# A change to a kernel

A Trainium2 kernel in raw Bass. Each change is traced through the code before it is run; then its result is given, and at the end why.

## The inputs

From the reference program:

~~~python
D_MODEL = 1024
BATCH = 1
SEQ = 512
DEPTH = 2
N_MEM = 256
HEAD_DIM = 64
ROPE_DIM = HEAD_DIM // 4
ROPE_THETA = 500000.0
RMS_EPS = 1e-6
N_TOK_HEADS = 12
N_MEM_HEADS = 4
MIX_WIDTH = (N_TOK_HEADS + N_MEM_HEADS) * HEAD_DIM
MEM_Q = N_MEM_HEADS * HEAD_DIM
D_FF = ((8 * D_MODEL // 3 + 255) // 256) * 256
Q_BLOCK = 128
DSA_KV_RANK = 128
DSA_NOPE = HEAD_DIM - ROPE_DIM
IDX_HEADS = 8
IDX_DIM = 64
DSA_TOPK_MAX = 256
DSA_COLS = [N_TOK_HEADS * HEAD_DIM, DSA_KV_RANK, ROPE_DIM,
            IDX_HEADS * IDX_DIM, IDX_DIM, IDX_HEADS, MEM_Q]
NSA_GROUPS = 2
NSA_HPG = N_TOK_HEADS // NSA_GROUPS
CMP_LEN = 32
CMP_STRIDE = 16
CMP_HIDDEN = 128
SLC_LEN = 64
SLC_TOP_MAX = 16
WIN = 512
NSA_Q_BLOCK = 64
FORCE_SCORE = 1e9
NSA_KV = NSA_GROUPS * HEAD_DIM
NSA_COLS = [N_TOK_HEADS * HEAD_DIM, NSA_KV, NSA_KV, NSA_KV, NSA_KV, NSA_KV, NSA_KV,
            N_TOK_HEADS * 3, MEM_Q]
N_A = (DEPTH + 1) // 2
N_B = DEPTH // 2
N_MIXERS = 2
N_GLA_LAYERS = (DEPTH + 1) // 2
def setup_inputs(seed=0):
    out = dict(first_inputs(seed))
    for name, value in second_inputs(seed + 1).items():
        if name != "x":
            out[name + "_2"] = value
    return out
def setup_inputs(seed=0):
    import zlib
    import numpy as np
    out = dict(_drawn_inputs(seed))
    spreads = {}
    factors = {'mem_norm': 8.0,
     'dsa_ckv_norm': 4.453,
     'nsa_cmp_pos_k': 64.0,
     'gla_b_gate_up_2': 8.0,
     'swa_sinks_2': 8.0,
     'ffn_norm': 3.913,
     'nsa_cmp_pos_v': 5.606,
     'nsa_cmp_k_w1': 4.038,
     'nsa_cmp_k_w2': 3.84}
    for name, (base, spread) in spreads.items():
        noise = np.random.default_rng([zlib.crc32(name.encode()), seed]).standard_normal(out[name].shape)
        drawn = base * np.exp(spread * noise) if base else spread * noise
        out[name] = __import__('jax').numpy.asarray(drawn.astype(out[name].dtype))
    for name, factor in factors.items():
        out[name] = (out[name] * factor).astype(out[name].dtype)
    return out
~~~

## The kernel

This version passes the check below. Parts that the changes do not touch are left out, as marked.

~~~python
from contextlib import ExitStack
import numpy as np
import concourse.bass as bass
from concourse import mybir
F32 = mybir.dt.float32
F32R = mybir.dt.float32r
BF16 = mybir.dt.bfloat16
I32 = mybir.dt.int32
ALU = mybir.AluOpType
ACT = mybir.ActivationFunctionType
AX = mybir.AxisListType
P = 128
SEQ, D, N_MEM, DEPTH = 512, 1024, 256, 2
KT = D // P
TT = SEQ // P
HD, ROPE = 64, 16
TOK_HEADS, MEM_HEADS = 12, 4
RANK, IDX_HEADS, IDX_DIM, TOPK = 128, 8, 64, 128
D_FF, D_FF2 = 2816, 4096
FT = D_FF // P
# ... lines 21 to 33 left out
GAINS = ["attn0", "attn1", "ffn0", "ffn1", "final", "mem0", "mem1", "mixpre0", "mixpre1", "mixpost0",
# ... lines 35 to 42 left out
def plan():
    jobs = [("sum.attn0", 0), ("ckv", 1), ("kidx", 1), ("ckvsum", 0), ("qidx0", 1), ("ckvinv", 0), ("rope.kidx", 0),
# ... lines 45 to 51 left out
    for l in range(DEPTH):
        if l == 1:
# ... lines 54 to 57 left out
            jobs += [(f"rope.ks{g}", 0) for g in range(2)] + [(f"rope.kw{g}", 0) for g in range(2)]
            jobs += [("cmp_k", 0), ("cmp_v", 0)]
            jobs += [("q1.0", 1)]
            for j in range(1, 6):
                jobs += [(f"q1.{j}", 1), (f"rope.q1.{j - 1}", 0)]
            jobs += [("vsw.a", 0), ("vsw.b", 2), ("rope.q1.5", 0), ("gates", 1)]
# ... lines 64 to 70 stand in the diff
    jobs += [("glr", 1), ("gk0", 1), ("inv.x", 0)]
    jobs += [(f"gk{h}", 1) for h in range(1, 4)] + [(f"gq{h}", 1) for h in range(4)]
    for h in range(4):
        jobs += [(f"gz{h}", 0), (f"gv{h}.a", 0), (f"gv{h}.b", 2)]
    for stage, h in GLA_STAGES:
        jobs += {"gate": [(f"gg{h}", 1)], "scores": [(f"gket{h}", 0), (f"gatt{h}", 0), (f"gds{h}", 0)],
# ... lines 77 to 92 left out
JOB, CHUNK, SMALL = {}, {}, {}
_chunks = _small = 0
for _n, (_name, _c) in enumerate(JOBS):
    JOB[_name], CHUNK[_name], SMALL[_name] = _n, _chunks, _small
    _chunks += _c
# ... lines 98 to 113 stand in the diff
PER_PAIR = {n: 18 if n.startswith("nsa") else 8 for n, _ in UNITS}
STREAMS = [[("dsa", 6, 0), ("mem0", 1, 0), ("mem0", 1, 1)],
           [("nsa0", 3, 0), ("nsa1", 3, 0), ("mem1", 1, 0), ("mem1", 1, 1)],
# ... lines 117 to 152 left out
def program(nc, A):
    with ExitStack() as ctx:
        def sb(name, shape, dt=F32, where=ctx):
            return where.enter_context(nc.sbuf_tensor(name, shape, dt))
        def sem(name):
            return ctx.enter_context(nc.semaphore(name))
# ... lines 159 to 165 left out
        with layer0, ExitStack() as s:
            q_dsa = sb("q_dsa", [P, TOK_HEADS, SEQ], F32R, s)
            k_dsa = [sb(f"k_dsa_{part}", [P, SEQ], F32R, s) for part in ("hi", "lo")]
# ... lines 169 to 171 left out
            with ExitStack() as s2:
                q0 = sb("q0", [P, 6, SEQ], where=s2)
                ckv = sb("ckv", [P, SEQ], where=s2)
# ... lines 175 to 178 left out
                widx = sb("widx", [P, TT, IDX_HEADS], where=s2)
                score = sb("score", [P, 2, SEQ], where=s2)
                widx_f = score[:, 0, :]
# ... lines 182 to 187 stand in the diff
        with ExitStack() as s:
            q1 = sb("q1", [P, 6, SEQ], where=s)
            qmem1 = sb("qmem1", [P, 2, SEQ], where=s)
            k_nsa = [sb(f"k_nsa_{part}", [P, 4, SEQ], F32R, s) for part in ("hi", "lo")]
# ... lines 192 to 213 left out
        with ExitStack() as s:
# ... lines 215 to 221 left out
            with ExitStack() as s2:
                glr = sb("glr", [P, SEQ], where=s2)
# ... lines 224 to 239 left out
            k_swa = [sb(f"k_swa_{part}", [P, 2, SEQ], F32R, s) for part in ("hi", "lo")]
# ... lines 241 to 254 left out
        h_hi = sb("h_hi", [P, KT, SEQ], F32R)
        h_lo = sb("h_lo", [P, KT, SEQ], F32R)
        tmp = sb("tmp", [P, 2, SEQ])
        sq = sb("sq", [P, 2, SEQ])
        sqacc = sb("sqacc", [P, SEQ])
        diag = sb("diag", [P, SEQ])
        spare = sb("spare", [P, SEQ])
        w_raw = sb("w_raw", [P, RAW, KT * P])
# ... lines 263 to 271 left out
        ones = sb("ones", [P, P])
        eps = sb("eps", [P, 1])
# ... lines 274 to 287 left out
        root, inv_root = rinv[:, 0:TT], oscale[:, 0:TT]
# ... lines 289 to 293 left out
        bank = [ctx.enter_context(nc.psum_tensor(f"bank{b}", [P, SEQ], F32)) for b in range(8)]
        score_bank, probT_bank, o_bank = bank[2:4] + bank[0:2], bank[4:6], bank[6:8]
        def output_place(kind, u, g):
            if kind.startswith("swa"):
                return o_bank[g // TT % 2][:, HD * (u % TT):HD * (u % TT + 1)]
            return o_bank[g % 2][:, 0:HD]
# ... lines 300 to 305 stand in the diff
        cmp_in, gla_in = sem("cmp_in"), sem("gla_in")
        raw_loaded = [sem(f"raw_loaded{b}") for b in range(RAW)]
        hi_ready, lo_ready = sem("hi_ready"), sem("lo_ready")
        chunks_used = sem("chunks_used")
        small_done = sem("small_done")
        evacuated = [sem(f"evacuated{b}") for b in range(2)]
        consts_made = sem("consts_made")
        sq_done, sq_added = sem("sq_done"), sem("sq_added")
        h_made, h_rounded = sem("h_made"), sem("h_rounded")
        h_ready = [sem("h_ready_even"), sem("h_ready_odd")]
# ... lines 316 to 321 stand in the diff
        x_normed, m_scaled = sem("x_normed"), sem("m_scaled")
        x_added = [sem("x_added_even"), sem("x_added_odd")]
        ckv_normed, roped = sem("ckv_normed"), sem("roped")
# ... lines 325 to 335 left out
        cat_rounded = sem("cat_rounded")
# ... lines 337 to 344 left out
        def col(name, k=0):
            n = GAINS.index(name) * KT + k if name in GAINS else len(GAINS) * KT + EXTRA.index(name)
            return cols[:, n:n + 1]
# ... lines 348 to 356 left out
        def of(name):
            return bank[JOB[name] % 2]
# ... lines 359 to 388 left out
        def _(sp):
# ... lines 390 to 409 left out
        def _(pool):
# ... lines 411 to 425 left out
            def stage(hh, kind, pair, u, i):
# ... lines 427 to 439 left out
                q, head, _ = split_queries(kind)
# ... lines 441 to 456 left out
                        pool.wait_ge(scores_ready, UNIT0[kind] + pair * per + u + 1 + per * i)
                        stage(hh, *at(per))
# ... lines 459 to 465 stand in the diff
                    nc.gpsimd.tensor_tensor(x[:, k, :], x[:, k, :], tmp[:, k % 2, :], ALU.add).then_inc(x_added[1], 1)
                    if name in FOLLOWED and k >= 3:
                        rest_of_gained(k - 2)
                if name in FOLLOWED:
                    rest_of_gained(KT - 1)
            def rest_of_norm(name, hi, lo, n=SEQ):
                for k in range(1, KT, 2):
                    pool.wait_ge(h_rounded, KT * NORMS.index(name) + k + 1)
                    nc.gpsimd.tensor_tensor(lo[:, k, :], norm_tile(k)[:, 0:n], hi[:, k, :].bitcast(F32), ALU.subtract).then_inc(h_ready[1], 1)
# ... lines 475 to 509 left out
            for j in range(6):
                pool.wait_ge(q_rounded, 2 * j + 2)
                for hh, (part, hi, lo) in enumerate(both_heads("dsa", j, q0[:, j, :])):
                    if j or hh:
                        pool.wait_ge(q_split, 2 * j + hh)
                    else:
# ... lines 516 to 523 stand in the diff
                pool.wait_ge(q_split, heads)
                attention_stream(pool, passes, attention_begin, pair_of_heads)
                start = norms(start, names)
            rests(start, N_CHUNKS)
            add_normed("mlppost1")
        @block.tensor
        def _(pe):
            def bank_free(n, per=0, i=0):
                if per or n >= 2:
                    pe.wait_ge(evacuated[n % 2], n // 2 + per // 2 * i)
            def chunk_ready(t, per=0, i=0):
                pe.wait_ge(lo_ready, t + 1 + per * i)
            def three(out, w, xs, first, last, swap=False):
                (wh, wl), (xh, xl) = w, xs
                for n, (a, b) in enumerate(((wh, xh), (wh, xl), (wl, xh))):
                    if swap:
                        a, b = b, a
                    r = nc.tensor.matmul(out, a, b, start=first and n == 0, stop=last and n == 2)
                return r
            def after_norm(out, t, xs, norm):
                for k in range(KT):
                    wh, wl = slot(t, k)
                    rounded(norm, k)
                    nc.tensor.matmul(out, wh, xs[0][:, k, :], start=k == 0, stop=False)
                    nc.tensor.matmul(out, wl, xs[0][:, k, :], start=False, stop=False)
                for k in range(KT):
                    normed(norm, k)
                    r = nc.tensor.matmul(out, slot(t, k)[0], xs[1][:, k, :], start=False, stop=k == KT - 1)
                return r
            def slot(t, k, width=P):
                return (w_hi[:, t % RING, k * P:k * P + width], w_lo[:, t % RING, k * P:k * P + width])
            def column_tile(name, hs=(h_hi, h_lo), n=SEQ, last=True, norm=None, cat=None):
                t = CHUNK[name]
                bank_free(JOB[name])
                chunk_ready(t)
                for k in range(0 if norm else KT):
                    if cat == "gla":
                        pe.wait_ge(go_split, k + 1)
                    elif cat:
                        wait_evacuated(pe, f"{cat}.{k}")
                    r = three(of(name)[:, 0:n], slot(t, k), (hs[0][:, k, :], hs[1][:, k, :]), k == 0, last and k == KT - 1)
                if norm:
                    r = after_norm(of(name)[:, 0:n], t, hs, norm)
                if last:
                    r.then_inc(chunks_used, 1)
# ... lines 569 to 608 left out
            def inverse_roots(job, n=SEQ):
                job = inverse_of(job)
                bank_free(JOB[job])
                pe.wait_ge(diag_ready, INVERSES.index(job) + 1)
                nc.tensor.matmul(of(job)[:, 0:n], ones[:, :], diag[:, 0:n], start=True, stop=True).then_inc(small_done, 1)
            def sum_squares(name, n=SEQ):
                b = 9 * SUMS.index(name)
                pe.wait_ge(sq_added, b + 9)
                if name == "final":
                    pe.wait_ge(gained_sq_added, KT + 2)
                    bank_free(JOB["sum.final"])
                    for n, src in enumerate((sqacc, spare)):
                        for a in range(TT):
                            r = nc.tensor.matmul(of("sum.final")[:, n * TT + a:n * TT + a + 1], src[:, a * P:(a + 1) * P], ones[:, 0:1],
                                                 start=True, stop=True)
                    r.then_inc(small_done, 1)
# ... lines 625 to 630 stand in the diff
                wait_evacuated(pe, name)
                nc.tensor.matmul(of(job)[:, :], perm[:, :], rope_tile(name)[0], start=True, stop=True).then_inc(small_done, 1)
            def index_scores(qt):
# ... lines 634 to 640 left out
            def scores(kind, pair, u, i):
# ... lines 642 to 662 left out
                if kind == "dsa":
                    ks, mask = [k[:, 0:n] for k in k_dsa], dsa_mask[:, qt, 0:n]
                elif kind.startswith("swa"):
                    ks, mask = [k[:, l, kts[0] * P:(qt + 1) * P] for k in k_swa], masks_b[:, 2 * P - n:2 * P]
                else:
                    ks, mask = [k[:, 2 * (br - 1) + l, 0:n] for k in k_nsa], masks_b[:, P:2 * P]
# ... lines 669 to 672 left out
            def transposes(kind, pair, u, i):
                _, qt, br = attention_unit(kind, u)
# ... lines 675 to 727 left out
            def up(prefix, tiles, norm):
                n0, t0 = JOB[f"{prefix}.0"], CHUNK[f"{prefix}.0"]
                with pe.Fori(0, tiles // 4) as i:
                    for u in range(4):
                        bank_free(n0 + u, 4, i)
                        chunk_ready(t0 + u, 4, i)
                        out = bank[(n0 + u) % 2][:, :]
                        if u == 0:
                            r = after_norm(out, t0 + u, (h_hi, h_lo), norm)
                        else:
# ... lines 738 to 743 stand in the diff
                    for j in range(step):
                        bank_free(n0 + j, step, i)
                        for c in range(per_tile):
                            t = t0 + j * per_tile + c
                            chunk_ready(t, step * per_tile, i)
# ... lines 749 to 754 left out
                            r.then_inc(chunks_used, 1)
            pe.sem_inc(transposed, 2)
            pe.sem_inc(pv_done, 2)
# ... lines 758 to 763 left out
            column_tile("ckv", norm="attn0")
# ... lines 765 to 777 left out
            column_tile("qidx3")
            rope("qidx2")
            column_tile("widx")
# ... lines 781 to 814 left out
            for l in range(DEPTH):
                if l == 1:
                    for s_ in ("kc", "vc", "ks", "kw"):
                        for g in range(2):
                            column_tile(f"{s_}{g}", norm="attn1" if f"{s_}{g}" == "kc0" else None)
# ... lines 820 to 855 left out
                    pe.wait_ge(q_split, 24)
                    pe.wait_ge(k_split, 5)
# ... lines 858 to 866 stand in the diff
            column_tile("gk0")
            inverse_roots("inv.x")
            for h in range(1, 4):
                column_tile(f"gk{h}")
# ... lines 871 to 873 left out
            for h in range(4):
                bank_free(JOB[f"gz{h}"])
                wait_evacuated(pe, "glr")
                nc.tensor.matmul(of(f"gz{h}")[:, :], w_gate[:, h * P:(h + 1) * P], glr[0:16, :], start=True, stop=True).then_inc(small_done, 1)
# ... lines 878 to 920 left out
            for stage, h in GLA_STAGES:
# ... lines 922 to 930 left out
                elif stage == "norm":
                    inverse_roots(f"gosum{h}")
            for l in range(DEPTH):
                if l == 1:
# ... lines 935 to 946 stand in the diff
                    to_tokens("sv", diag)
                    for name in ("sk0", "sk1", "svT"):
# ... lines 949 to 963 left out
        def _(act):
# ... lines 965 to 970 left out
            def split_ahead(t):
                while following[0] <= min(t + AHEAD, N_CHUNKS - 1):
                    split(following[0])
                    following[0] += 1
# ... lines 975 to 987 left out
            def deviation(job, n=SEQ, scale=1.0):
                if job == "sum.final":
                    wait_evacuated(act, job)
                    nc.scalar.activation(rinv[:, 0:2 * TT], oscale[:, 0:2 * TT], ACT.Sqrt, bias=eps[:, 0:1]).then_inc(root_ready, 1)
                    return
                if job[4:] in ROOTED:
                    wait_evacuated(act, job)
                    nc.scalar.activation(root[:, :], inv_root[:, :], ACT.Sqrt).then_inc(root_ready, 1)
                    return
                product(job)
                nc.scalar.activation(root[:, 0:n // P], of(job)[:, 0:n // P], ACT.Sqrt, scale=scale, bias=eps[:, 0:1]).then_inc(evacuated[JOB[job] % 2], 1)
            def round_norm(name, hi, n=SEQ):
                for k in range(KT):
                    act.wait_ge(h_made, KT * NORMS.index(name) + k + 1)
                    nc.scalar.activation(hi[:, k, :], norm_tile(k)[:, 0:n], ACT.Copy).then_inc(h_rounded, 1)
            def round_gained(name, added):
                for k in range(KT):
                    act.wait_ge(x_added[k % 2], added + k // 2 + 1)
# ... lines 1006 to 1011 stand in the diff
                    n = (qt - 1) * IDX_HEADS + h
                    act.wait_ge(idx_ready, n + 1)
# ... lines 1014 to 1017 left out
                for h in range(IDX_HEADS):
# ... lines 1019 to 1024 left out
                    nc.scalar.activation(weighed[n % 2][:, 0:n_], relu_l[:, n % 2, 0:n_], ACT.Identity,
                                         scale=widx[:, qt, h:h + 1]).then_inc(idx_weighed, 1)
            def round_queries(kind, j, tile):
                for part, hi, _ in both_heads(kind, j, tile):
                    nc.scalar.activation(hi, part, ACT.Copy).then_inc(q_rounded, 1)
            def exponentials(kind, pair, u, i):
                _, qt, br = attention_unit(kind, u)
# ... lines 1032 to 1045 left out
            def move_transposed(kind, pair, u, i):
                _, qt, br = attention_unit(kind, u)
# ... lines 1048 to 1051 left out
                nc.scalar.activation(probT[:, g % 2, 0:n], probT_bank[g % 2][:, 0:n], ACT.Copy).then_inc(probT_ready[g % 2], 1)
# ... lines 1053 to 1058 left out
            def pair_of_heads(per, at):
                for u in range(per):
                    if at(u + 3):
                        exponentials(*at(u + 3))
# ... lines 1063 to 1072 stand in the diff
                with act.Fori(0, steps - over) as i:
                    body(i, lambda u: split(t0 + u + AHEAD, per, i))
                following[0] = t0 + per * (steps - over) + AHEAD
                if over:
# ... lines 1077 to 1092 stand in the diff
                t0, n0 = CHUNK[f"mup{l}{half}.0"], JOB[f"mup{l}{half}.0"]
                c0 = 2 * FT + HALF_FT * (2 * l + half)
                def body(i, ahead):
                    for f in range(4):
                        ahead(f)
                        act.wait_ge(chunks_used, t0 + f + 1 + 4 * i)
                        act.wait_ge(act_made, c0 + f - 1 + 4 * i)
                        nc.scalar.activation(sq[:, f % 2, :], bank[(n0 + f) % 2][:, :], ACT.Relu).then_inc(relu_done, 1)
                        act.wait_ge(act_made, c0 + f + 1 + 4 * i)
                        nc.scalar.activation(mact_hi[:, bass.ds(4 * i + f, 1), :].rearrange("p a n -> p (a n)"), tmp[:, f % 2, :], ACT.Copy).then_inc(act_rounded, 1)
                loop(t0, HALF_FT // 4, 4, body)
            def down(prefix, per_tile, step, name, src):
                t0, n0 = CHUNK[f"{prefix}.0"], JOB[f"{prefix}.0"]
                def body(i, ahead):
                    for j in range(step):
                        for c in range(per_tile):
                            ahead(j * per_tile + c)
                        act.wait_ge(evacuated[(n0 + j) % 2], (n0 + j) // 2 + 1 + step // 2 * i)
# ... lines 1111 to 1113 left out
                        if name == "final":
                            act.wait_ge(gained_sq_added, j + 1 + step * i)
                            nc.scalar.activation(tmp[:, j % 2, :], tile, ACT.Square,
                                                 scale=cols[:, bass.ds(GAINS.index("final") * KT + j + step * i, 1)]).then_inc(gained_sq_done, 1)
# ... lines 1118 to 1170 left out
            for l in range(DEPTH):
                if l == 1:
# ... lines 1173 to 1196 left out
                    for n in range(4):
                        act.wait_ge(roped, 13 + n)
                        nc.scalar.activation(k_nsa[0][:, n, :], k_raw[:, n, :], ACT.Copy).then_inc(k_rounded, 1)
# ... lines 1200 to 1211 left out
                    move("qmem1.0", qmem1[:, 0, :], scale=SCALE)
                    move("gatesT", gates[:, :, :], of("gatesT")[:, :].rearrange("p (a n) -> p a n", a=TT)[:, :, 0:3 * TOK_HEADS])
                    move("qmem1.1", qmem1[:, 1, :], scale=SCALE)
                    attention_stream(act, STREAMS[1], attention_begin, pair_of_heads)
                concat(f"cat{l}", l)
# ... lines 1217 to 1225 stand in the diff
            act.dma_start(w_gate[:, :], A["w_gate"]).then_inc(gla_in, 16)
            act.dma_start(gla_mask[:, :], A["gla_mask"]).then_inc(gla_in, 16)
            round_norm("mixpre0", h_hi)
            move("glr", glr[:, :])
# ... lines 1230 to 1233 left out
            for h in range(4):
# ... lines 1235 to 1237 left out
                nc.scalar.activation(g_ab[:, :], of(f"gz{h}")[:, :], ACT.Abs, bias=col(f"gla_b{h}")).then_inc(g_absed, 1)
                act.wait_ge(g_absed, h + 1)
                nc.scalar.activation(g_ab[:, :], g_ab[:, :], ACT.Exp, scale=-1.0).then_inc(act_step, 1)
                act.wait_ge(act_step, 2 + h)
                nc.scalar.activation(g_ab[:, :], g_ab[:, :], ACT.Ln, bias=1.0).then_inc(g_logged, 1)
# ... lines 1243 to 1252 left out
            for stage, h in GLA_STAGES:
# ... lines 1254 to 1258 left out
                elif stage == "outputs":
                    for j in range(2):
# ... lines 1261 to 1264 left out
                        nc.scalar.activation(g_o[j][:, h, :], of(name)[:, :], ACT.Copy).then_inc(act_step, 1)
                        nc.scalar.activation(sq[:, j, :], of(name)[:, :], ACT.Square).then_inc(evacuated[JOB[name] % 2], 1)
                elif stage == "sum":
                    deviation(f"gosum{h}", scale=float(KT // 2))
                elif stage == "split":
                    wait_product(act, f"gg{KT - 1}")
                    for j in range(2):
                        act.wait_ge(go_made, 2 * h + j + 1)
                        nc.scalar.activation(h_hi[:, 2 * h + j, :], gsilu[:, 2 * h + j, :], ACT.Copy).then_inc(go_rounded, 1)
# ... lines 1274 to 1281 stand in the diff
                        round_queries("swa0", j, sq_q[:, j, :])
                    for g in range(2):
                        split_ahead(CHUNK[f"sk{g}"])
                        act.wait_ge(swa_biased, KT + 2 + g)
                        nc.scalar.activation(k_swa[0][:, g, :], sk[:, g, :], ACT.Copy).then_inc(k_rounded, 1)
# ... lines 1287 to 1309 left out
        def _(dve):
            steps = [0]
            def step(ins):
                steps[0] += 1
                ins.then_inc(dve_step, 1)
                dve.wait_ge(dve_step, steps[0])
# ... lines 1316 to 1331 left out
            def on_diagonal(by_token, a=TT):
                nc.vector.scalar_tensor_tensor(diag[:, 0:a * P].rearrange("p (a n) -> p a n", a=a), ident[:, :].unsqueeze(1).to_broadcast([P, a, P]),
                                               float(D), by_token[:, 0:a].unsqueeze(2).to_broadcast([P, a, P]), ALU.mult, ALU.mult).then_inc(diag_ready, 1)
# ... lines 1335 to 1345 left out
            def inverse(job, n=SEQ):
                roots_on_diagonal(job, n)
                wait_product(dve, inverse_of(job))
                return of(inverse_of(job))[:, 0:n]
            def release(job):
                dve.sem_inc(evacuated[JOB[inverse_of(job)] % 2], 1)
            def norm(name, src, hi, lo, rstd, n=SEQ):
                b = NORMS.index(name)
                def whole(k):
                    if k >= 4:
                        dve.wait_ge(h_ready[k % 2], KT // 2 * b + k // 2 - 1)
                    nc.vector.scalar_tensor_tensor(norm_tile(k)[:, 0:n], src[:, k, :], both_gains[:, k:k + 1] if name == "mixpre0" else col(name, k),
                                                   rstd, ALU.mult, ALU.mult).then_inc(h_made, 1)
                if b:
                    for part in range(2):
                        dve.wait_ge(h_ready[part], KT // 2 * b)
                whole(0)
                whole(1)
                for k in range(0, KT, 2):
                    if k + 2 < KT:
                        whole(k + 2)
                    dve.wait_ge(h_rounded, KT * b + k + 1)
                    nc.vector.tensor_tensor(lo[:, k, :], norm_tile(k)[:, 0:n], hi[:, k, :].bitcast(F32), ALU.subtract).then_inc(h_ready[0], 1)
                    if k + 2 < KT:
                        whole(k + 3)
                dve.wait_ge(h_made, KT * (b + 1))
# ... lines 1372 to 1402 left out
            def maximum(kind, pair, u, i):
                _, qt, br = attention_unit(kind, u)
# ... lines 1405 to 1429 left out
            def move_transposed(kind, pair, u, i):
                _, qt, br = attention_unit(kind, u)
# ... lines 1432 to 1436 left out
            def output(kind, pair, u, i):
# ... lines 1438 to 1480 left out
                else:
                    factor = oscale[:, s4:s4 + 1]
                    if br == 1:
# ... lines 1484 to 1487 left out
                        nc.vector.tensor_tensor(oscale[:, s4:s4 + 2], rinv[:, s4:s4 + 2], gates[:, qt, gate2], ALU.mult).then_inc(oscale_ready, 1)
                        dve.wait_ge(oscale_ready, 2 * r2 + 2 + 20 * i)
                dve.wait_ge(pv_done, g + 3 + per * i)
                if nsa:
                    dve.wait_ge(o_done, g + 2 + per * i)
                    nc.vector.scalar_tensor_tensor(o_tok[:, qt, of_head], out[:, 0:HD], factor, o_tok[:, qt, of_head], ALU.mult, ALU.add).then_inc(o_done, 1)
                else:
                    nc.vector.tensor_scalar(o_tok[:, qt, of_head], out[:, 0:HD], factor, None, ALU.mult).then_inc(o_done, 1)
# ... lines 1496 to 1500 left out
            def pair_of_heads(per, at):
                for u in range(per):
                    if at(u + 4):
                        maximum(*at(u + 4))
                    if at(u + 2) and moved_by_vector(at(u + 2)[0], at(u + 2)[2]):
# ... lines 1506 to 1526 stand in the diff
                                                act_hi[:, j, :].rearrange("p a n -> p (a n)").bitcast(F32), ALU.subtract).then_inc(act_ready, 1)
            def up_relu(l, half):
                n0, t0 = JOB[f"mup{l}{half}.0"], CHUNK[f"mup{l}{half}.0"]
                c0, r0 = 2 * FT + HALF_FT * (2 * l + half), HALF_FT * (2 * l + half)
                with dve.Fori(0, HALF_FT // 4) as i:
                    for f in range(4):
                        b = n0 + f
                        dve.wait_ge(relu_done, r0 + f + 1 + 4 * i)
                        nc.vector.tensor_tensor(tmp[:, f % 2, :], sq[:, f % 2, :], bank[b % 2][:, :], ALU.mult).then_inc(act_made, 1)
                        dve.wait_ge(act_made, c0 + f + 1 + 4 * i)
                        dve.sem_inc(evacuated[b % 2], 1)
                        dve.wait_ge(act_rounded, c0 + f + 1 + 4 * i)
                        j = bass.ds(4 * i + f, 1)
                        nc.vector.tensor_tensor(mact_lo[:, j, :].rearrange("p a n -> p (a n)"), tmp[:, f % 2, :],
                                                mact_hi[:, j, :].rearrange("p a n -> p (a n)").bitcast(F32), ALU.subtract).then_inc(act_ready, 1)
            def down(prefix, per_tile, step_, name, dst, add):
                n0, t0 = JOB[f"{prefix}.0"], CHUNK[f"{prefix}.0"]
# ... lines 1544 to 1546 left out
                with dve.Fori(0, KT // step_) as i:
                    for j in range(step_):
# ... lines 1549 to 1551 left out
                        ins = nc.vector.tensor_tensor(d, d, b, ALU.add) if add else nc.vector.tensor_copy(d, b)
# ... lines 1553 to 1576 left out
            nc.vector.scalar_tensor_tensor(ckv_n[:, :], ckv[:, :], col("ckv"), rstd, ALU.mult, ALU.mult).then_inc(ckv_normed, 1)
# ... lines 1578 to 1604 left out
            for l in range(DEPTH):
                if l == 1:
# ... lines 1607 to 1613 left out
                    for c, s_ in enumerate("kv"):
                        for g in range(2):
# ... lines 1616 to 1618 left out
                            for half in range(2):
# ... lines 1620 to 1624 left out
                                ins = nc.vector.tensor_tensor(out, win, pos, ALU.add)
                                ins.then_inc(cmp_built, 1)
                            dve.wait_ge(cmp_built, 4 * c + 2 * g + 2)
                            dve.sem_inc(evacuated[JOB[name] % 2], 1)
# ... lines 1629 to 1639 left out
                    attention_stream(dve, STREAMS[1], attention_begin, pair_of_heads)
                concat(f"cat{l}", l)
                zero_sum(f"ffn{l}")
                for j in range(KT):
# ... lines 1644 to 1652 stand in the diff
            wait_product(dve, "inv.final")
            norm("mixpre0", x, h_hi, h_lo, of("inv.final")[:, :])
            release("sum.final")
            on_diagonal(oscale)
            wait_product(dve, "inv.x")
            for k in range(KT):
                nc.vector.scalar_tensor_tensor(x[:, k, :], x[:, k, :], col("final", k), of("inv.x")[:, :], ALU.mult, ALU.mult).then_inc(x_normed, 1)
# ... lines 1660 to 1663 left out
            for h in range(4):
                name = f"gz{h}"
                dve.wait_ge(g_absed, h + 1)
                nc.vector.tensor_scalar(g_la[:, :], of(name)[:, :], col(f"gla_b{h}"), 0.0, ALU.add, ALU.min).then_inc(evacuated[JOB[name] % 2], 1)
# ... lines 1668 to 1686 left out
            def gla_scores(h):
# ... lines 1688 to 1691 left out
                for n in range(N_CHUNK - 1):
# ... lines 1693 to 1696 left out
                    if n:
                        dve.wait_ge(state_made, (N_CHUNK - 2) * h + n)
                        ins = nc.vector.scalar_tensor_tensor(state[:, h % 2, n + 1, :], state[:, h % 2, n, :], decay[:, h, n:n + 1], state_bank(n),
# ... lines 1700 to 1706 left out
            def gla_norm(h):
                wait_product(dve, f"goinv{h}")
                rstd = of(f"goinv{h}")
                for j in range(2):
# ... lines 1711 to 1714 left out
                    nc.vector.tensor_tensor(gsilu[:, 2 * h + j, :], tmp[:, j, :], gsilu[:, 2 * h + j, :], ALU.mult).then_inc(go_made, 1)
            def gla_split(h):
                for j in range(2):
                    k = 2 * h + j
                    dve.wait_ge(go_rounded, k + 1)
                    nc.vector.tensor_tensor(h_lo[:, k, :], gsilu[:, k, :], h_hi[:, k, :].bitcast(F32), ALU.subtract).then_inc(go_split, 1)
# ... lines 1721 to 1728 left out
                    gla_split(h)
            for l in range(DEPTH):
                if l == 1:
# ... lines 1732 to 1745 stand in the diff
                    for j in range(KT):
                        projected(f"sq{j}", j, sq_q[:, j, :], col("swa_b_q", j), SCALE)
                        if j:
                            rest_of_queries("swa0", j - 1, sq_q[:, j - 1, :])
                    projected("sv", KT, diag[:, :], col("swa_bv"))
# ... lines 1751 to 1819 left out
def weight_stream(v):
    out = []
    w = v["dsa_w_in"][0]
    q, ckv, k_rope, q_idx, k_idx, w_idx, q_mem = np.split(w, np.cumsum([768, 128, 16, 512, 64, 8]).tolist(), 1)
    gap = np.zeros((D, HD - ROPE), w.dtype)
    out += [by_columns(a) for a in (ckv, twice(k_idx), q_idx, w_idx, twice(np.concatenate([k_rope, gap], 1)), q, v["mem_w_kv"][0], q_mem, v["mem_w_kv"][1])]
    for l in range(DEPTH):
        if l == 1:
            w = v["nsa_w_in"][0]
            q, kc, vc, ks, vs, kw, vw, gates, q_mem = np.split(w, np.cumsum([768] + [128] * 6 + [36]).tolist(), 1)
# ... lines 1830 to 1837 left out
    q, k, vv, g, glr = np.split(w, np.cumsum([512, 512, 1024, 1024]).tolist(), 1)
# ... lines 1839 to 1850 left out
def shape_constants():
    inv = 500000.0 ** (-np.arange(0, ROPE, 2, dtype=np.float64) / ROPE)
# ... lines 1853 to 1911 left out
~~~

## The check

Each version is built for the chip and then run in the instruction-level simulator with its race detector on. The run must end, and the outputs must be finite and agree with the reference within bounds. A version can fail by a data race, a semaphore race, a deadlock, NaN or inf, wrong values, a read of memory that it has not written, or a refusal by the build. The simulator fills memory that was never written with NaN and refuses most reads of bytes that still belong to an earlier tile. The race detector takes semaphore waits and drains, with what follows from them, as order. Queue order serves between TensorE's matmuls and transposes, except in the row-tile case below; on another engine it does not order a compute instruction's write after an earlier compute instruction's read, whatever the distance. It also counts as data races, when nothing orders them, two engines on one PSUM bank and 32-partition quadrant, reads included; two matmuls from different row tiles of one tiling mode into one bank and quadrant; and two Pool instructions in which different Q7 cores both read or both write the same 16 partitions, the cores being counted from each operand's start partition. A wait on an engine's compute instruction covers its earlier compute instructions. Most reads of SBUF or PSUM bytes last written under another tensor's name are refused, padding included.

## Change 1, to the kernel above

~~~diff
--- before.py
+++ after.py
@@ -64,7 +64,6 @@
             jobs += [("qmem1.0", 1), ("gatesT", 0), ("qmem1.1", 1)]
         jobs += [(f"cat{l}.{j}", 0) for j in range(KT)]
         jobs += [(f"wo{l}.{j}", 1) for j in range(KT)]
-        jobs += [(f"sum.ffn{l}", 0)]
         jobs += [(f"up{l}.{j}", 1) for j in range(2 * FT)]
         jobs += [(f"down{l}.{j}", 3) for j in range(KT)]
         jobs += [("sum.attn1" if l == 0 else "sum.final", 0)]
@@ -98,16 +97,19 @@
     _small += _c == 0
 N_CHUNKS = _chunks
 INVERSES = [name for name, _ in JOBS if "inv" in name]
-INVERSES.insert(INVERSES.index("inv.mixpost1"), "inv.mixpre1")
-GAINED = ["mlppre0", "mixpre1", "mlppre1"]
+for _late, _next in (("ffn0", "attn1"), ("ffn1", "final"), ("mixpre1", "mixpost1")):
+    INVERSES.insert(INVERSES.index(f"inv.{_next}"), f"inv.{_late}")
+GAINED = ["ffn0", "ffn1", "mlppre0", "mixpre1", "mlppre1"]
+AFTER_ADD = ["mlppre0", "mixpre1", "mlppre1"]
 FOLLOWED = {"mixpost0": "mlppre0", "mlppost0": "mixpre1", "mixpost1": "mlppre1"}
-ROOTED = ["final", "mlppost0", "mixpre1", "mlppost1"]
-FIRST = {"attn0": "ckv", "mem0": "qidx3", "mem1": "widx", "ffn0": "up0.0", "attn1": "kc0", "ffn1": "up1.0", "mixpre0": "glr",
+ROOTED = ["ffn0", "ffn1", "final", "mlppost0", "mixpre1", "mlppost1"]
+LATE = ["ffn0", "ffn1", "mixpre1"]
+FIRST = {"attn0": "ckv", "mem0": "qidx3", "mem1": "widx", "attn1": "kc0", "mixpre0": "glr",
          "mlppre0": "mup00.0", "mixpre1": "sq0", "mlppre1": "mup10.0"}
 SUMS = ["attn0", "mem", "ffn0", "attn1", "ffn1", "final", "mixpost0", "mlppre0", "mlppost0",
         "mixpre1", "mixpost1", "mlppre1", "mlppost1"]
 SUMMED = ["mixpost0", "mlppost0", "mixpost1", "mlppost1"]
-NORMS = ["attn0", "mem0", "mem1", "ffn0", "attn1", "ffn1", "mixpre0"]
+NORMS = ["attn0", "mem0", "mem1", "attn1", "mixpre0"]
 UNITS = [("dsa", 48), ("mem0", 16), ("nsa0", 54), ("nsa1", 54), ("mem1", 16), ("swa0", 32), ("swa1", 32)]
 UNIT0 = {n: sum(c for _, c in UNITS[:k]) for k, (n, _) in enumerate(UNITS)}
 STAGED = {"dsa": 0, "mem0": 12, "nsa0": 16, "nsa1": 22, "mem1": 28, "swa0": 32, "swa1": 40}
@@ -182,6 +184,9 @@
                 top8 = sb("top8", [P, 8], where=s2)
             q_stage0 = sb("q_stage0", [P, 2, SEQ], F32R, s)
             o_tok0 = sb("o_tok0", [P, TT, D], where=s)
+        with ExitStack() as s:
+            cat_hi = sb("cat_hi", [P, KT, SEQ], F32R, s)
+            cat_lo = sb("cat_lo", [P, KT, SEQ], F32R, s)
         with ExitStack() as s:
             act_hi = sb("act_hi", [P, FT, SEQ], F32R, s)
             act_lo = sb("act_lo", [P, FT, SEQ], F32R, s)
@@ -300,6 +305,9 @@
         def index_bank(n):
             return bank[2 + n % 6]
         late_sum_bank, late_inverse_bank = bank[6], bank[7]
+        rstd_late = spare
+        def concat_of(n):
+            return (cat_hi, cat_lo) if n < 2 else (h_hi, h_lo)
         def state_bank(n):
             return bank[2 + n % 6][:, 0:2 * P]
         consts_in, mem_in, x_in = sem("consts_in"), sem("mem_in"), [sem("x_in0"), sem("x_in1")]
@@ -316,6 +324,7 @@
         diag_ready, root_ready = sem("diag_ready"), sem("root_ready")
         late_sum, late_inverse, swa_biased = sem("late_sum"), sem("late_inverse"), sem("swa_biased")
         act_made, act_rounded, act_ready = sem("act_made"), sem("act_rounded"), sem("act_ready")
+        gate_normed, silu_done, up_normed = sem("gate_normed"), sem("silu_done"), sem("up_normed")
         gain_made = sem("gain_made")
         gain_rounded, gain_split = sem("gain_rounded"), [sem("gain_split_even"), sem("gain_split_odd")]
         gained_sq_done, gained_sq_added = sem("gained_sq_done"), sem("gained_sq_added")
@@ -459,7 +468,7 @@
             def add_normed(name):
                 b = SUMMED.index(name)
                 def rest_of_gained(k):
-                    pool.wait_ge(gain_made, KT // 2 * GAINED.index(FOLLOWED[name]) + k // 2 + 1)
+                    pool.wait_ge(gain_made, KT // 2 * AFTER_ADD.index(FOLLOWED[name]) + k // 2 + 1)
                     nc.gpsimd.tensor_tensor(h_lo[:, k, :], gained[:, k // 2, :], h_hi[:, k, :].bitcast(F32), ALU.subtract).then_inc(gain_split[1], 1)
                 for k in range(1, KT, 2):
                     pool.wait_ge(m_scaled, KT * b + k + 1)
@@ -516,8 +525,8 @@
                         pool.wait_ge(idx_added, 3 * IDX_HEADS)
                     nc.gpsimd.tensor_tensor(lo, part, hi.bitcast(F32), ALU.subtract).then_inc(q_split, 1)
             pool.wait_ge(q_split, 12)
-            for passes, after, heads, names in ((STREAMS[0], "wo0.0", 12, ["ffn0", "attn1"]),
-                                                (STREAMS[1], "wo1.0", 24, ["ffn1", "mixpre0", "mlppre0", "mixpre1"]),
+            for passes, after, heads, names in ((STREAMS[0], "wo0.0", 12, ["attn1"]),
+                                                (STREAMS[1], "wo1.0", 24, ["mixpre0", "mlppre0", "mixpre1"]),
                                                 (STREAMS[2], "mix1.0", 40, ["mlppre1"])):
                 rests(start, CHUNK[after] + AHEAD)
                 start = CHUNK[after] + AHEAD
@@ -625,6 +634,14 @@
                     inverse_roots("sum.final")
                     return
                 sum_of("memsum" if name == "mem" else f"sum.{name}", [sqacc], n, name not in GAINED and name != "mem")
+            def sum_late(name):
+                pe.wait_ge(sq_added, 9 * (SUMS.index(name) + 1))
+                for a in range(TT):
+                    r = nc.tensor.matmul(late_sum_bank[:, a:a + 1], sqacc[:, a * P:(a + 1) * P], ones[:, 0:1], start=True, stop=True)
+                r.then_inc(late_sum, 1)
+            def inverse_late(name):
+                pe.wait_ge(diag_ready, INVERSES.index(f"inv.{name}") + 1)
+                nc.tensor.matmul(late_inverse_bank[:, :], ones[:, :], diag[:, :], start=True, stop=True).then_inc(late_inverse, 1)
             def rope(name):
                 job = f"rope.{name}"
                 bank_free(JOB[job])
@@ -738,6 +755,27 @@
                             for k in range(KT):
                                 r = three(out, slot(t0 + u, k), (h_hi[:, k, :], h_lo[:, k, :]), k == 0, k == KT - 1)
                         r.then_inc(chunks_used, 1)
+            def up_late(prefix, tiles, norm):
+                n0, t0 = JOB[f"{prefix}.0"], CHUNK[f"{prefix}.0"]
+                def tile(u, i=0):
+                    bank_free(n0 + u, 4, i)
+                    chunk_ready(t0 + u, 4, i)
+                    return bank[(n0 + u) % 2][:, :]
+                def products(out, u, ks):
+                    for k in ks:
+                        r = three(out, slot(t0 + u, k), (h_hi[:, k, :], h_lo[:, k, :]), k == 0, k == KT - 1)
+                    return r
+                after_norm(tile(0), t0, (h_hi, h_lo), norm).then_inc(chunks_used, 1)
+                sum_late(norm)
+                second = tile(1)
+                products(second, 1, range(KT // 2))
+                inverse_late(norm)
+                products(second, 1, range(KT // 2, KT)).then_inc(chunks_used, 1)
+                for u in range(2, 4):
+                    products(tile(u), u, range(KT)).then_inc(chunks_used, 1)
+                with pe.Fori(1, tiles // 4) as i:
+                    for u in range(4):
+                        products(tile(u, i), u, range(KT)).then_inc(chunks_used, 1)
             def down(prefix, hi, lo, tiles, per_tile, step, before):
                 n0, t0 = JOB[f"{prefix}.0"], CHUNK[f"{prefix}.0"]
                 with pe.Fori(0, KT // step) as i:
@@ -858,9 +896,8 @@
                     attention_stream(pe, STREAMS[1], attention_begin, pair_of_heads)
                 concat(f"cat{l}", f"mem{l}", UNIT0[f"mem{l}"] + 16)
                 for j in range(KT):
-                    column_tile(f"wo{l}.{j}", cat=None if j else f"cat{l}")
-                sum_squares(f"ffn{l}")
-                up(f"up{l}", 2 * FT, f"ffn{l}")
+                    column_tile(f"wo{l}.{j}", (cat_hi, cat_lo), cat=None if j else f"cat{l}")
+                up_late(f"up{l}", 2 * FT, f"ffn{l}")
                 down(f"down{l}", act_hi, act_lo, FT, 3, 4, FT * l)
                 sum_squares("attn1" if l == 0 else "final")
             column_tile("glr", norm="mixpre0")
@@ -935,12 +972,8 @@
                     for j in range(KT):
                         column_tile(f"sq{j}", norm=None if j else "mixpre1")
                         if j == 1:
-                            pe.wait_ge(sq_added, 9 * (SUMS.index("mixpre1") + 1))
-                            for a in range(TT):
-                                r = nc.tensor.matmul(late_sum_bank[:, a:a + 1], sqacc[:, a * P:(a + 1) * P], ones[:, 0:1], start=True, stop=True)
-                            r.then_inc(late_sum, 1)
-                            pe.wait_ge(diag_ready, INVERSES.index("inv.mixpre1") + 1)
-                            nc.tensor.matmul(late_inverse_bank[:, :], ones[:, :], diag[:, :], start=True, stop=True).then_inc(late_inverse, 1)
+                            sum_late("mixpre1")
+                            inverse_late("mixpre1")
                     column_tile("sv")
                     for g in range(2):
                         column_tile(f"sk{g}")
@@ -1006,6 +1039,9 @@
                     nc.scalar.activation(h_hi[:, k, :], x[:, k, :], ACT.Identity, scale=col(name, k)).then_inc(gain_rounded, 1)
                     if k % 2:
                         nc.scalar.activation(gained[:, k // 2, :], x[:, k, :], ACT.Identity, scale=col(name, k)).then_inc(gain_made, 1)
+            def root_late(name):
+                act.wait_ge(late_sum, LATE.index(name) + 1)
+                nc.scalar.activation(root[:, :], late_sum_bank[:, 0:TT], ACT.Sqrt, bias=eps[:, 0:1]).then_inc(root_ready, 1)
             def index_logits(qt):
                 n_ = (qt + 1) * P
                 def relu(h):
@@ -1063,10 +1099,11 @@
                     if at(u + 2) and not moved_by_vector(at(u + 2)[0], at(u + 2)[2]):
                         move_transposed(*at(u + 2))
             def concat(prefix, n):
+                hi, _ = concat_of(n)
                 for j in range(KT):
                     name = f"{prefix}.{j}"
                     product(name)
-                    nc.scalar.activation(h_hi[:, j, :], of(name)[:, :], ACT.Copy).then_inc(cat_rounded, 1)
+                    nc.scalar.activation(hi[:, j, :], of(name)[:, :], ACT.Copy).then_inc(cat_rounded, 1)
             def loop(t0, steps, per, body):
                 split_ahead(t0 - 1)
                 over = t0 + per * steps + AHEAD > N_CHUNKS
@@ -1077,16 +1114,15 @@
                     last = steps - 1
                     body(last, lambda u: split_ahead(t0 + per * last + u))
             def up_gated(l):
-                n0, t0 = JOB[f"up{l}.0"], CHUNK[f"up{l}.0"]
+                t0 = CHUNK[f"up{l}.0"]
                 def body(i, ahead):
                     for f in range(2):
-                        b = n0 + 2 * f
+                        c = FT * l + f
                         ahead(2 * f)
-                        act.wait_ge(chunks_used, t0 + 2 * f + 1 + 4 * i)
-                        act.wait_ge(act_made, FT * l + f + 2 * i)
-                        nc.scalar.activation(sq[:, f, :], bank[b % 2][:, :], ACT.Silu).then_inc(evacuated[b % 2], 1)
+                        act.wait_ge(gate_normed, c + 1 + 2 * i)
+                        nc.scalar.activation(sq[:, f, :], sq[:, f, :], ACT.Silu).then_inc(silu_done, 1)
                         ahead(2 * f + 1)
-                        act.wait_ge(act_made, FT * l + f + 1 + 2 * i)
+                        act.wait_ge(act_made, c + 1 + 2 * i)
                         nc.scalar.activation(act_hi[:, bass.ds(2 * i + f, 1), :].rearrange("p a n -> p (a n)"), tmp[:, f, :], ACT.Copy).then_inc(act_rounded, 1)
                 loop(t0, FT // 2, 4, body)
             def up_relu(l, half):
@@ -1217,9 +1253,10 @@
                 for j in range(KT):
                     split_ahead(CHUNK[f"wo{l}.{j}"])
                     wait_evacuated(act, f"wo{l}.{j}")
+                    nc.scalar.activation(h_hi[:, j, :], x[:, j, :], ACT.Identity, scale=col(f"ffn{l}", j)).then_inc(gain_rounded, 1)
                     square(j, f"ffn{l}", x[:, j, :])
-                deviation(f"sum.ffn{l}")
-                round_norm(f"ffn{l}", h_hi)
+                split_ahead(CHUNK[f"up{l}.0"])
+                root_late(f"ffn{l}")
                 up_gated(l)
                 down(f"down{l}", 3, 4, "attn1" if l == 0 else "final", x)
             deviation("sum.final")
@@ -1274,8 +1311,7 @@
             for l in range(DEPTH):
                 if l == 1:
                     split_ahead(CHUNK["sq0"])
-                    act.wait_ge(late_sum, 1)
-                    nc.scalar.activation(root[:, :], late_sum_bank[:, 0:TT], ACT.Sqrt, bias=eps[:, 0:1]).then_inc(root_ready, 1)
+                    root_late("mixpre1")
                     for j in range(KT):
                         split_ahead(CHUNK[f"sq{j}"])
                         act.wait_ge(swa_biased, j + 1)
@@ -1506,21 +1542,37 @@
                         move_transposed(*at(u + 2))
                     output(*at(u))
             def concat(prefix, n):
+                hi, lo = concat_of(n)
                 for j in range(KT):
                     name = f"{prefix}.{j}"
                     dve.wait_ge(cat_rounded, KT * n + j + 1)
-                    nc.vector.tensor_tensor(h_lo[:, j, :], of(name)[:, :], h_hi[:, j, :].bitcast(F32), ALU.subtract).then_inc(evacuated[JOB[name] % 2], 1)
+                    nc.vector.tensor_tensor(lo[:, j, :], of(name)[:, :], hi[:, j, :].bitcast(F32), ALU.subtract).then_inc(evacuated[JOB[name] % 2], 1)
+            def rest_late(name, k):
+                dve.wait_ge(gain_rounded, KT * GAINED.index(name) + k + 1)
+                nc.vector.scalar_tensor_tensor(h_lo[:, k, :], x[:, k, :], col(name, k), h_hi[:, k, :].bitcast(F32),
+                                               ALU.mult, ALU.subtract).then_inc(gain_split[k % 2], 1)
+            def inverse_late(name):
+                dve.wait_ge(root_ready, ROOTED.index(name) + 1)
+                step(nc.vector.reciprocal(inv_root, root))
+                on_diagonal(inv_root)
+                dve.wait_ge(late_inverse, LATE.index(name) + 1)
+                step(nc.vector.tensor_copy(rstd_late[:, :], late_inverse_bank[:, :]))
             def up_gated(l):
                 n0, t0 = JOB[f"up{l}.0"], CHUNK[f"up{l}.0"]
                 with dve.Fori(0, FT // 2) as i:
                     for f in range(2):
                         c = FT * l + f
-                        b = n0 + 2 * f + 1
+                        b = n0 + 2 * f
+                        dve.wait_ge(chunks_used, t0 + 2 * f + 1 + 4 * i)
+                        nc.vector.tensor_tensor(sq[:, f, :], bank[b % 2][:, :], rstd_late[:, :], ALU.mult).then_inc(gate_normed, 1)
+                        dve.wait_ge(gate_normed, c + 1 + 2 * i)
+                        dve.sem_inc(evacuated[b % 2], 1)
                         dve.wait_ge(chunks_used, t0 + 2 * f + 2 + 4 * i)
-                        dve.wait_ge(evacuated[(b - 1) % 2], (b - 1) // 2 + 1 + 2 * i)
-                        nc.vector.tensor_tensor(tmp[:, f, :], sq[:, f, :], bank[b % 2][:, :], ALU.mult).then_inc(act_made, 1)
-                        dve.wait_ge(act_made, c + 1 + 2 * i)
-                        dve.sem_inc(evacuated[b % 2], 1)
+                        nc.vector.tensor_tensor(tmp[:, f, :], bank[(b + 1) % 2][:, :], rstd_late[:, :], ALU.mult).then_inc(up_normed, 1)
+                        dve.wait_ge(up_normed, c + 1 + 2 * i)
+                        dve.sem_inc(evacuated[(b + 1) % 2], 1)
+                        dve.wait_ge(silu_done, c + 1 + 2 * i)
+                        nc.vector.tensor_tensor(tmp[:, f, :], sq[:, f, :], tmp[:, f, :], ALU.mult).then_inc(act_made, 1)
                         dve.wait_ge(act_rounded, c + 1 + 2 * i)
                         j = bass.ds(2 * i + f, 1)
                         nc.vector.tensor_tensor(act_lo[:, j, :].rearrange("p a n -> p (a n)"), tmp[:, f, :],
@@ -1644,9 +1696,9 @@
                     name = f"wo{l}.{j}"
                     wait_product(dve, name)
                     nc.vector.tensor_tensor(x[:, j, :], x[:, j, :], of(name)[:, :], ALU.add).then_inc(evacuated[JOB[name] % 2], 1)
+                    rest_late(f"ffn{l}", j)
                     add_square(j, f"ffn{l}")
-                norm(f"ffn{l}", x, h_hi, h_lo, inverse(f"sum.ffn{l}"))
-                release(f"sum.ffn{l}")
+                inverse_late(f"ffn{l}")
                 up_gated(l)
                 down(f"down{l}", 3, 4, "attn1" if l == 0 else "final", x, True)
             roots_of_two_norms()
@@ -1732,14 +1784,10 @@
                     zero_sum("mixpre1")
                     for k in range(KT):
                         add_square(k, "mixpre1")
-                    dve.wait_ge(root_ready, ROOTED.index("mixpre1") + 1)
-                    step(nc.vector.reciprocal(inv_root, root))
-                    on_diagonal(inv_root)
-                    dve.wait_ge(late_inverse, 1)
-                    step(nc.vector.tensor_copy(spare[:, :], late_inverse_bank[:, :]))
+                    inverse_late("mixpre1")
                     def projected(name, n, out, bias, *scale):
                         wait_product(dve, name)
-                        nc.vector.tensor_tensor(out, of(name)[:, :], spare[:, :], ALU.mult).then_inc(evacuated[JOB[name] % 2], 1)
+                        nc.vector.tensor_tensor(out, of(name)[:, :], rstd_late[:, :], ALU.mult).then_inc(evacuated[JOB[name] % 2], 1)
                         wait_evacuated(dve, name)
                         nc.vector.tensor_scalar(out, out, bias, *(scale or [None]), *([ALU.add] + [ALU.mult] * len(scale))).then_inc(swa_biased, 1)
                         dve.wait_ge(swa_biased, n + 1)
~~~

### Trace

1. Hunks in order.
 - plan(): `sum.ffn{l}` jobs go.
 - Tables: INVERSES, GAINED, ROOTED, LATE, AFTER_ADD, FIRST and NORMS change. These set thresholds on `diag_ready`, `gain_rounded`, `root_ready`, `late_*`, `h_ready` and `gain_made`.
 - SBUF: `cat_hi`, `cat_lo` [P, 8, 512] F32R in their own scope. `rstd_late = spare`, plus `concat_of`.
 - Semaphores: `gate_normed`, `silu_done`, `up_normed`.
 - Pool: `gain_made` now counts by AFTER_ADD; "ffn0" and "ffn1" leave the norm lists.
 - PE: `sum_late` (bank 6), `inverse_late` (bank 7), `up_late`; `wo` reads cat.
 - Act: `root_late`, concat into cat, Silu in place in `sq`, `h_hi` written per `wo` tile, a new `split_ahead(CHUNK[f"up{l}.0"])`.
 - DVE: concat, `rest_late`, `inverse_late`, the new `up_gated`, and shared helpers for mixpre1.

2. Space and aliasing. Each cat tensor takes 8*512*4 = 16384 bytes per partition, 32 KiB together, in a scope that is closed again; `act_hi` alone takes 22*2 = 44 KiB in a sibling scope, so the peak does not grow. Could cat lie on `o_tok0`, which the concat still reads? Below `o_tok0` stand `q_dsa` 24 KiB, `k_dsa` 4 KiB and `q_stage0` 4 KiB, which is 32 KiB at least. In layer 1, `q1` 12, `qmem1` 4 and `k_nsa` 16 KiB also fill 32 KiB before anything later in that scope. tenants named here are attention operands, and Act writes only after `product(name)`, a PE result that follows attention. That closes on the printed sizes.

3. Who writes cat before `wo` reads it? Act writes `hi[:, j, :]` and increments `cat_rounded`; DVE waits `KT * n + j + 1`, writes `lo`, and increments `evacuated`. PE's tile `wo.0` waits `wait_evacuated(pe, f"{cat}.{k}")` for each k. Both halves are ordered and written under their own name.

4. `h_hi` during `wo`. Act writes `h_hi[:, j, :]` after `wo{l}.{j}` is evacuated, while PE reads cat for later tiles. The last readers of `h_hi` are projections ahead of attention on PE. `rest_late` waits `gain_rounded` at 8*0+k+1 for ffn0 (1 to 8) and 8*1+k+1 for ffn1 (9 to 16), then increments `gain_split[k % 2]`, four per parity. mlppre0 then starts at 17, its index being 2. `gain_made` is incremented only in `round_gained`, so counting by AFTER_ADD (0, 1, 2) is consistent. The bodies of `rounded` and `normed` are left out.

5. Late root. `root_ready` increments run ffn0, ffn1, final, mlppost0, mixpre1, mlppost1, matching ROOTED. `late_sum` and `late_inverse` reach 1, 2, 3 for ffn0, ffn1, mixpre1, matching LATE. Could Act's write of `root` in `rinv` meet DVE's attention reads? Act waits `late_sum`, which follows `sq_added` from DVE, and that covers earlier DVE work. Closed.

6. `up_late` on PE, l = 0. Tile 0 goes to bank n0 % 2 and increments `chunks_used`. `sum_late` then writes bank 6, half of tile 1 runs, `inverse_late` waits on DVE's diag, and the rest follows. DVE's diag depends on `late_sum` and Act's root only, so there is no cycle through tile 1. Tiles 2 and 3 wait for banks that `up_gated` releases. The Fori runs i = 1 to 10, completing 44 tiles. Banks 6 and 7 are disjoint from the two product banks.

7. `up_gated`, c = 0, i = 0. DVE waits `chunks_used` t0+1, writes `sq[0]`, and waits `gate_normed` 1 before releasing the bank. Act waits the same value, applies Silu and gives `silu_done` 1. DVE waits `up_normed` 1 and `silu_done` 1, then writes `tmp[0]` and gives `act_made` 1. Act rounds and DVE subtracts. Middle trip i = 5, f = 1: c+1+2i = 12 on each semaphore, the twelfth increment. Last trip i = 10, f = 1: 22. Next write of `sq[f]` by DVE: its `act_rounded` wait for the same f covers Act's Silu and DVE's own multiply. The next `tmp[f]` write follows a `gate_normed` wait on DVE later than the `act_lo` subtraction, which covers it. These counts agree.

8. The new Act line. Before it, the `wo` loop ends with `split_ahead(CHUNK[f"wo{l}.{j}"])` at j = 7. The up chunks follow directly, so that argument is t0-1 with t0 = CHUNK["up{l}.0"]. The helper says `while following[0] <= min(t + AHEAD, N_CHUNKS - 1): split(following[0])`. Afterwards `following[0]` = t0+AHEAD. The added `split_ahead(CHUNK[f"up{l}.0"])` then splits chunk t0+AHEAD and leaves `following[0]` = t0+AHEAD+1.

9. Does the loop allow for that extra chunk? `loop(t0, FT // 2, 4, body)` starts with `split_ahead(t0 - 1)`, now a no-op. Inside `act.Fori` the call is `body(i, lambda u: split(t0 + u + AHEAD, per, i))`, with no test of `following`. At i = 0, u = 0 (`ahead(2 * f)`, f = 0) it is split(t0+AHEAD): the same chunk again. Next come t0+1+AHEAD, t0+2+AHEAD, and so on. On leaving, `following[0] = t0 + per * (steps - over) + AHEAD` is assigned, hiding the repeat. The old code had `deviation` and `round_norm` there, neither of which split ahead, so the loop began exactly at `following[0]`. For the over case only the last step uses `split_ahead`, and up0 is far from the end of the stream.

10. Consequence of the repeat. The body of `split` is left out, but its products are visible: `w_hi[:, t % RING, :]` and a count on `hi_ready`; the low half follows on another engine (the Pool `rests` work), and `lo_ready` is what PE tests as t+1. The first split of t0+AHEAD lets the low-half reader take `w_hi` and `w_raw`. The second split rewrites the same `w_hi` slot using waits computed for the same t, already satisfied; nothing printed makes Act wait for that low-half reader. Only slot reuse waits exist, and those concern chunk t-RING. `root_late` waits only for PE's sum, which needs chunk t0, not t0+AHEAD.

11. The second count also leaves `hi_ready` one ahead of the chunks. From t0+AHEAD+1 on, a reader waiting for t+1 passes after the duplicate, before Act has written that chunk's high half. Every later chunk inherits the shift. `w_raw` could likewise be refilled while Act still reads. The surplus makes waits pass early, so it points to unordered accesses and not to a stall. `hi_ready` is still raised by one engine in order, so a semaphore race is less apt.

12. Weighing. Cat, the late norm, the banks and the new counters close. The duplicate split is determined by host-side arithmetic and occurs on every schedule, in layer 0 already. The forecast is a data race on the weight ring between Act's high halves and their readers; wrong values would come behind it. The residual doubt is the unprinted body of `split`.

Verdict before the run: it fails with a data race (chance of passing: 6 in 100).

### Result

The version failed with a data race.

~~~text
RaceCondition: Single-core race (core 0)
READ(w_raw) without proper synchronization with prior op WRITE(w_raw) that updates raw_loaded1 to 304, but this READ only waited on raw_loaded1 >= 288. The prior op is SDMA packets on HWDGE queue of SP (qSPDynamicHW) engines 0,1,2,3,4,5,6,7,8,9,10,11,12,13,14,15 (#47 on engine 0).
Prior Instruction I-88 :  SP DMACopy out=[dt.float32@w_raw_set+1024:[[2048, 128], [1, 1024]], R64[SP_bcreg0_lo:SP_bcreg0_hi]] in=[dt.float32@in_weights_set:R[SP_tmp_86][[1024, 128], [1, 1024]], R64[SP_bcreg0_lo:SP_bcreg0_hi]] queue=qSPDynamicHW mode=Copy oob_is_err=True cce_op=AluOpType.bypass single_packet=False ant_dge_precooked=True  update:S[raw_loaded1]+=16
Current Instruction I-10120 : ACT Activation wait:S[chunks_used]>=R[Activation_tmp_10117] out=[dt.float32r@w_hi_set+3072:[[4096, 128], [1, 1024]]] in=[dt.float32@w_raw_set+1024:[[2048, 128], [1, 1024]], 0, 1, 0] func=ActivationFunctionType.Copy  update:S[hi_ready]++1
~~~

## Trying a fix

Steps 8 to 11 found it: I-10120 is the repeated split in `act.Fori`. `raw_loaded1 >= 288` names load 18 of that buffer, while SP's load 19 (304) refills it after the first split. The line that splits the extra chunk must go; `loop` already supplies it.

~~~diff
--- before.py
+++ after.py
@@ -1256,5 +1256,4 @@
                     nc.scalar.activation(h_hi[:, j, :], x[:, j, :], ACT.Identity, scale=col(f"ffn{l}", j)).then_inc(gain_rounded, 1)
                     square(j, f"ffn{l}", x[:, j, :])
-                split_ahead(CHUNK[f"up{l}.0"])
                 root_late(f"ffn{l}")
                 up_gated(l)
~~~

In both layers `following[0]` is t0+AHEAD on entry, so every chunk is split once and `hi_ready` keeps its count. No new deadlock appears: `sum_late` needs only chunk t0, and the loop splits t0+AHEAD before its first `gate_normed` wait, so tile 1 gets its weights. What remains is a second fault behind this one, for instance a left-out user of `spare` or of `norm_tile`; the printed orders for the new counters hold. Chance of passing: 80 in 100.

The patched version passed the check.

The run confirms that removing the line ends the reported race in the simulator; the patched version was not run on a chip. It cures the fault, adding no order and keeping the late norm. Given up is only the early split of t0+AHEAD, ahead of `root_late`'s wait. The forecast's "so tile 1 gets its weights" assumes AHEAD of at least 1, and the order of SP's refill is likewise inferred, as SP's body is left out.

## Why change 1 failed

A staging slot may be reloaded once its last counted reader is done, so every read of a chunk must be ordered before the reload that follows it. Splitting every chunk exactly once kept that true before the change. The Trainium skill's page "DMA: Bandwidth & Descriptors" states that data has landed only at the full count; a repeat that waits for the earlier load could on a chip copy a later chunk's bytes, whole or partial.

The trace in hindsight. The forecast was right. Steps 8 and 9 decided it, by following `following[0]` to the loop's first trip.

Step 12 names another pair, "between Act's high halves and their readers"; the reported pair is SP's load of `w_raw` against Act's read of it. Step 11 had that pair only as an aside, "`w_raw` could likewise be refilled while Act still reads".

Step 10's "Only slot reuse waits exist" rested on the unprinted body of `split`; the message shows a wait on `chunks_used` and says that the read had waited on `raw_loaded1`. The race of the low-half reader was not reported.

The patched version differs from the failing one by this line alone and passed, so the check found no fault in the cat buffers, the late norms or the new counters.

To carry over. When a prefetch call is added ahead of a loop that computes its chunk numbers itself, compare the first chunk the loop takes with the prefetch counter. A chunk taken twice rereads a staging slot that the next load may already own.
